# A change to a kernel

A Trainium2 kernel in Tile. Each change is traced through the code before it is run; then its result is given, and at the end why.

## The inputs

From the reference program:

~~~python
D_MODEL = 1024
BATCH = 1
SEQ = 512
DEPTH = 1
PLE_DIM = 256
HEAD_DIM = 64
BRANCH_WIDTH = D_MODEL // 2
N_BRANCHES = 3
NSA_HEADS = BRANCH_WIDTH // HEAD_DIM
NSA_KV_GROUPS = 2
NSA_HPG = NSA_HEADS // NSA_KV_GROUPS
NSA_KV_WIDTH = NSA_KV_GROUPS * HEAD_DIM
NSA_GATE_WIDTH = 3 * NSA_HEADS
CMP_BLOCK = 32
CMP_STRIDE = 16
CMP_HIDDEN = 2 * HEAD_DIM
SEL_BLOCK = 64
SEL_TOPK = 16
WINDOW = 512
Q_BLOCK = 128
SG_GROUPS = 8
SG_CHUNK = 128
RWKV_HEADS = BRANCH_WIDTH // HEAD_DIM
DECAY_LORA = 64
AAA_LORA = 64
RK_SHIFT_WIDTH = 3 * BRANCH_WIDTH + DECAY_LORA + AAA_LORA
IN_SIZES = (BRANCH_WIDTH, 6 * NSA_KV_WIDTH, NSA_GATE_WIDTH, BRANCH_WIDTH,
            BRANCH_WIDTH, BRANCH_WIDTH, BRANCH_WIDTH,
            RK_SHIFT_WIDTH, BRANCH_WIDTH, N_BRANCHES * D_MODEL)
N_IN = 7 * BRANCH_WIDTH + 6 * NSA_KV_WIDTH + NSA_GATE_WIDTH + RK_SHIFT_WIDTH + N_BRANCHES * D_MODEL
NORM_EPS = 1e-6
LN_EPS = 1e-5
GN_EPS = 64e-5
MASK_NEG = -1e30
FORCE_BONUS = 1e4
~~~

The reference program's inputs, by name, type and shape:

~~~text
x: float32 [1, 512, 1024]
p: float32 [1, 1, 512, 256]
norm_g: float32 [1, 1024]
w_in: float32 [1, 1024, 9112]
cmp_w1: float32 [1, 2, 32, 64, 128]
cmp_w2: float32 [1, 2, 128, 64]
cmp_pe: float32 [1, 2, 32, 64]
sg_ln_g: float32 [1, 512]
sg_ln_b: float32 [1, 512]
sg_w: float32 [1, 8, 128, 128]
sg_b: float32 [1, 8, 128]
rk_mu: float32 [1, 1664]
rk_w0: float32 [1, 512]
rk_w2: float32 [1, 64, 512]
rk_a0: float32 [1, 512]
rk_a2: float32 [1, 64, 512]
rk_kk: float32 [1, 8, 64]
rk_ka: float32 [1, 8, 64]
rk_rk: float32 [1, 8, 64]
rk_lnx_g: float32 [1, 512]
rk_lnx_b: float32 [1, 512]
w_branch: float32 [1, 3, 512, 1024]
w_o: float32 [1, 1024, 1024]
ple_norm_g: float32 [1, 1024]
w_ple_gate: float32 [1, 1024, 1024]
w_ple_proj: float32 [1, 256, 1024]
final_norm_g: float32 [1024]
~~~

## The kernel

This version passes the check below. Parts that the changes do not touch are left out, as marked.

~~~python
import math
from contextlib import ExitStack
import concourse.bass as bass
import concourse.tile as tile
from concourse import mybir
from concourse.masks import make_identity
from concourse._compat import with_exitstack
F32 = mybir.dt.float32
R = mybir.dt.float32r
BF = mybir.dt.bfloat16
AF = mybir.ActivationFunctionType
OP = mybir.AluOpType
AX = mybir.AxisListType
PSUM = bass.MemoryType.PSUM
NEG = -1e30
WE, NR, NH, NL = 560, 4, 5, 5
NG = 4
XL = "GV"
XB = 4
XP = 3
KL = "V"
KCA = 3
BS = 3
BO = 1
BP = 2
PS = "VVSG"
ATT = (3, 2, 1, 0)
HOLD = (-1,) * 10 + (1, 2, 3, 4, 5, 6)
CH = {("nz", 3): 7, ("nz", 2): 5}
LV = (("su", 0), ("su", 1), ("sv", 0), ("sv", 1))
LA = 1
C0 = math.exp(-0.5)
O_NQ, O_NKC, O_NVC, O_NKS, O_NVS, O_NKW, O_NVW = 0, 512, 640, 768, 896, 1024, 1152
O_NZ, O_SU, O_SV, O_SZ, O_RS, O_RZ, O_MG = 1304, 1816, 2328, 2840, 3352, 5016, 5528
def f(ap):
    return ap.bitcast(F32)
@with_exitstack
def hybrid_kernel(ctx, tc, x, p, norm_g, w_in, cmp_w1, cmp_w2, cmp_pe, sg_ln_g, sg_ln_b, sg_w, sg_b,
# ... lines 39 to 41 left out
    V, S, G, PE, SY = nc.vector, nc.scalar, nc.gpsimd, nc.tensor, nc.sync
# ... lines 43 to 45 left out
    const = ctx.enter_context(tc.tile_pool(name="const", bufs=1))
    wp = ctx.enter_context(tc.tile_pool(name="wp", bufs=2))
    kp_ctx = ExitStack()
    keep = kp_ctx.enter_context(tc.tile_pool(name="keep", bufs=1))
    pmm = ctx.enter_context(tc.tile_pool(name="pmm", bufs=2, space=PSUM))
    def mm(o, a, b, start, stop, **kw):
        return PE.matmul(o, a, b, start=start, stop=stop, **kw).ins
    ph_ = {"l": V}
    def wload(segs, nk):
        n = sum(s[2] for s in segs)
        m = nk * n
        raw = wp.tile([128, WE], F32, tag="wr", name="wr", bufs=NR)
        h = wp.tile([128, WE], R, tag="wh", name="wh", bufs=NH)
        l = wp.tile([128, WE], R, tag="wl", name="wl", bufs=NL)
# ... lines 60 to 64 left out
        S.copy(h[:, :m], raw[:, :m])
        ph_["l"].tensor_tensor(l[:, :m], raw[:, :m], f(h[:, :m]), OP.subtract)
        return (h[:, :m].rearrange("p (k n) -> p k n", n=n), l[:, :m].rearrange("p (k n) -> p k n", n=n))
    def wparts(segs, nk):
        per = WE // sum(s[2] for s in segs)
        hs, ls = [], []
        for k0 in range(0, nk, per):
            kn = min(per, nk - k0)
            h, l = wload([(w, c0, cn, k0) for w, c0, cn in segs], kn)
            for k in range(kn):
                hs.append(h[:, k, :])
                ls.append(l[:, k, :])
        return hs, ls
    ident = const.tile([128, 128], F32, name="ident")
    make_identity(nc, ident)
    identb = const.tile([128, 128], BF, name="identb")
    V.tensor_copy(identb, ident)
    trib = const.tile([128, 128], BF, name="trib")
    G.memset(trib, 0.0)
    G.affine_select(out=trib, in_=trib, pattern=[[-1, 128]], compare_op=OP.is_ge, fill=NEG, base=0,
                    channel_multiplier=1)
    cmask = const.tile([128, 4, 32], BF, name="cmask")
    G.memset(cmask, 0.0)
    G.affine_select(out=cmask, in_=cmask, pattern=[[128, 4], [-16, 32]], compare_op=OP.is_ge, fill=NEG,
                    base=-31, channel_multiplier=1)
    rowm = const.tile([128, 1], F32, name="rowm")
    G.memset(rowm, 1.0)
    G.affine_select(out=rowm, in_=rowm, pattern=[[0, 1]], compare_op=OP.is_ge, fill=0.0, base=-31,
                    channel_multiplier=1)
    gmask = const.tile([128, 2, 64], BF, name="gmask")
# ... lines 95 to 99 left out
    smask = const.tile([128, 8, 64], BF, name="smask")
    G.memset(smask, 1.0)
    G.memset(smask[:, :, 0:1], 0.0)
    tri = const.tile([128, 128], BF, name="tri")
    G.memset(tri, 1.0)
    G.affine_select(out=tri, in_=tri, pattern=[[1, 128]], compare_op=OP.is_ge, fill=0.0, base=0,
                    channel_multiplier=-1)
    mhalf = const.tile([128, 32], F32, name="mhalf")
    G.memset(mhalf, -0.5)
    bones = const.tile([128, 128], BF, name="bones")
# ... lines 110 to 112 left out
    hind = const.tile([128, 4, 8], F32, name="hind")
# ... lines 114 to 117 left out
    ng8 = const.tile([8, 128], F32, name="ng8")
    ngp = const.tile([128, 8], F32, name="ngp")
    par = const.tile([128, 128], F32, name="par")
    pcol = {}
    def pc(nm, i=0, n=1):
        return par[:, pcol[nm] + i:pcol[nm] + i + n]
    hp_ctx = ExitStack()
    hp = hp_ctx.enter_context(tc.tile_pool(name="hp", bufs=1, side="right"))
    hH = hp.tile([128, 8, 512], R, name="hH")
    hL = hp.tile([128, 8, 512], R, name="hL")
    def fm_block(c0, n, evac, w=None, srcH=None, srcL=None, nk=8, pool=None):
        hs, ls = wparts([(w_in if w is None else w, c0, n)], nk)
        sH, sL = (hH, hL) if srcH is None else (srcH, srcL)
        ps = pmm.tile([128, 512], F32, tag="mm", name="mm_ps")
        for k in range(nk):
            mm(ps[:n], hs[k], sH[:, k, :], k == 0, False)
            mm(ps[:n], hs[k], sL[:, k, :], False, False)
            mm(ps[:n], ls[k], sH[:, k, :], False, k == nk - 1)
        evac(ps)
    def tm_chunk(segs, srcH, srcL, nk, evac):
        n = sum(s[2] for s in segs)
        hs, ls = wparts(segs, nk)
        for t in range(4):
            ts = slice(t * 128, (t + 1) * 128)
            ps = pmm.tile([128, 512], F32, tag="mm", name="mm_ps")
            for k in range(nk):
                mm(ps[:, :n], srcH[:, k, ts], hs[k], k == 0, False)
                mm(ps[:, :n], srcH[:, k, ts], ls[k], False, False)
                mm(ps[:, :n], srcL[:, k, ts], hs[k], False, k == nk - 1)
            evac(t, ps)
    hcp = []
    xp_ctx = ExitStack()
    xp = xp_ctx.enter_context(tc.tile_pool(name="xp", bufs=1))
    xps = xp_ctx.enter_context(tc.tile_pool(name="xps", bufs=XP, space=PSUM))
    xs_ = xp.tile([128, 4, 1024], F32, name="xs_")
    ssx = xp.tile([128, 4], F32, name="ssx")
    rsx = xp.tile([128, 4], F32, name="rsx")
# ... lines 155 to 158 left out
    pw = pw_ctx.enter_context(tc.tile_pool(name="pw", bufs=1, side="right"))
    prow = pw.tile([128, 128], F32, name="prow")
    G.memset(prow, 0.0)
    row = 0
# ... lines 163 to 179 left out
    for nm, w in (("su", 512), ("sv", 512), ("sz", 512), ("rz", 512), ("nz", 512), ("y1", 512), ("sg", 512)):
        dr[nm] = tc.dram_tile([NG * 128 if nm == "sg" else 512, w], F32, name="dr_" + nm)
    ng_ps = xps.tile([128, 8], F32, tag="par", name="ng_ps", bufs=1)
    PE.transpose(ng_ps, ng8, ident[0:8, 0:8])
    V.tensor_copy(ngp, ng_ps)
    for t in range(4):
        ts = slice(t * 128, (t + 1) * 128)
        sqj = xp.tile([128, 1024], F32, tag="sqj", name="sqj", bufs=2)
        S.activation(sqj, xs_[:, t, :], AF.Square, accum_out=ssx[:, t:t + 1])
# ... lines 189 to 191 left out
        for a in range(2):
            ks = slice(4 * a, 4 * a + 4)
            ps = xps.tile([128, 4, 128], F32, tag="xt", name="xt_ps")
            for k in range(4):
                PE.transpose(ps[:, k, :], xs_[:, t, (4 * a + k) * 128:(4 * a + k + 1) * 128], ident)
            tg = xp.tile([128, 4, 128], F32, tag="tg", name="tg", bufs=XB)
            V.tensor_tensor(tg, ps, ngp[:, 4 * a:4 * a + 4].unsqueeze(2).to_broadcast([128, 4, 128]), OP.mult)
            hcp.append(S.copy(hH[:, ks, ts], tg).ins)
            (V if XL[a] == "V" else G).tensor_tensor(hL[:, ks, ts], tg, f(hH[:, ks, ts]), OP.subtract)
    xp_ctx.close()
    AR = keep.tile([128, 2, 4, 512], F32, name="AR")
    kt_, rt = AR[:, 0], AR[:, 1]
    vt = keep.tile([128, 4, 512], F32, name="vt")
    ph_["l"] = V if KL == "V" else G
    st_ctx = ExitStack()
    stp = st_ctx.enter_context(tc.tile_pool(name="stp", bufs=2))
    kcst = const.tile([128, 2, 2, 32], R, name="kcst")
    vcst = const.tile([128, 2, 128], R, name="vcst")
    hm = const.tile([128, 4], F32, name="hm")
    G.memset(hm, 0.0)
    for hh in range(4):
        G.memset(hm[32 * hh:32 * hh + 32, hh:hh + 1], 1.0)
    cp_ctx = ExitStack()
    cpp = cp_ctx.enter_context(tc.tile_pool(name="cpp", bufs=1))
    cps = cp_ctx.enter_context(tc.tile_pool(name="cps", bufs=1, space=PSUM))
    kc2 = cpp.tile([128, 2, 2, 512], F32, name="kc2")
    G.memset(kc2[64:128, :, :, 496:512], 0.0)
    with tc.issue_after(hcp[KCA]):
        wkc = [wparts([(w_in, O_NKC + 128 * kv, 128)], 8) for kv in range(2)]
    for half in range(2):
        c0 = half * 256
        for kv in range(2):
            hs, ls = wkc[kv]
            ps = pmm.tile([128, 512], F32, tag="mm", name="mm_ps")
            for k in range(8):
                mm(ps[:, :256], hs[k], hH[:, k, c0:c0 + 256], k == 0, False)
                mm(ps[:, :256], hs[k], hL[:, k, c0:c0 + 256], False, False)
                mm(ps[:, :256], ls[k], hH[:, k, c0:c0 + 256], False, k == 7)
            sh = 16 if half else 0
            with tc.issue_after(hcp[-1]):
                for g in range(2):
# ... lines 233 to 236 left out
    pp_ps = cps.tile([128, 128], F32, tag="par", name="par_ps")
# ... lines 238 to 240 left out
    hw = const.tile([128, 3, 4], F32, name="hw")
    V.tensor_scalar(hw[:, 0, :], pc("w0", 0, 4), 0.5, None, op0=OP.mult)
    V.tensor_scalar(hw[:, 1, :], pc("a0", 0, 4), 0.5, None, op0=OP.mult)
    V.tensor_scalar(hw[:, 2, :], pc("ka", 0, 4), 0.5, None, op0=OP.mult)
    omu = const.tile([128, 13], F32, name="omu")
    V.tensor_scalar(omu, pc("mu", 0, 13), -1.0, 1.0, op0=OP.mult, op1=OP.add)
    kam = const.tile([128, 4], F32, name="kam")
    V.tensor_scalar(kam, hw[:, 2, :], -1.0, 1.0, op0=OP.mult, op1=OP.add)
    ph_["l"] = G
    w2t = cpp.tile([128, 2, 128], F32, name="w2t")
# ... lines 251 to 254 left out
    for kv in range(2):
        w1t = cpp.tile([128, 16, 128], F32, tag="w1t", name="w1t", bufs=2)
        for lh in range(2):
            SY.dma_start(w1t[lh * 64:lh * 64 + 64], cmp_w1[0, kv, lh * 16:lh * 16 + 16].rearrange("l d h -> d l h"))
        blk = cpp.tile([128, 16, 64], F32, tag="blk", name="blk", bufs=2)
        src = kc2[:, kv].rearrange("p g (n l) -> p l (g n)", l=16)
        V.tensor_tensor(blk, src, pc("pe", kv * 16, 16).unsqueeze(2).to_broadcast([128, 16, 64]), OP.add)
        w1.append(w1t)
        bl.append(blk)
    hid = cps.tile([128, 128], F32, tag="hid", name="hid")
    for l in range(16):
        for kv in range(2):
            mm(hid[kv * 64:kv * 64 + 64], bl[kv][:, l, :], w1[kv][:, l, :], l == 0, l == 15, skip_group_check=True)
    th = cpp.tile([128, 128], F32, tag="th", name="th")
    S.activation(th, hid, AF.Tanh, scale=0.5)
    V.scalar_tensor_tensor(th, th, 1.0, hid, op0=OP.add, op1=OP.mult)
    slp2 = cps.tile([128, 128], F32, tag="slp", name="slp")
    PE.transpose(slp2, th, ident)
    for kv in range(2):
        slp = slp2[:, kv * 64:kv * 64 + 64]
        sl = cpp.tile([128, 2, 4, 32], F32, tag=f"sl{kv}", name="sl")
        if kv == 0:
            sl = sl[:, 0, 0:2, :].rearrange("p g n -> p (g n)")
            V.tensor_copy(sl, slp)
            pk = cps.tile([128, 64], F32, tag="pk", name="pk")
            mm(pk, w2t[:, 0, :], sl, True, True)
            pk2 = pk.rearrange("p (g n) -> p g n", g=2)
            S.activation(kcst[:, :, 0, :], pk2, AF.Copy, scale=0.5)
            V.scalar_tensor_tensor(kcst[:, :, 1, :], pk2, 0.5, f(kcst[:, :, 0, :]), op0=OP.mult, op1=OP.subtract)
        else:
            V.tensor_copy(sl, slp.rearrange("p (g n) -> p g n", g=2).unsqueeze(2).to_broadcast([128, 2, 4, 32]))
            for g in range(2):
                pk = cps.tile([128, 64], F32, tag="pk", name="pk")
                mm(pk, sl[:, g].rearrange("p a n -> p (a n)"), w2t[:, 1, 0:64], True, True)
                S.activation(vcst[:, g, 0:64], pk, AF.Copy, scale=0.5)
                V.scalar_tensor_tensor(vcst[:, g, 64:128], pk, 0.5, f(vcst[:, g, 0:64]),
                                       op0=OP.mult, op1=OP.subtract)
    sh_ctx = ExitStack()
    shp = sh_ctx.enter_context(tc.tile_pool(name="shp", bufs=1, side="right"))
    wla = shp.tile([128, 512], F32, name="wla")
    Sb = [shp.tile([128, 513], F32, name=f"Sb{i}") for i in range(2)]
    for i in range(2):
        G.memset(Sb[i][:, 0:1], 0.0)
    nsb = [0]
    def rs_block(b):
        def ev_s(ps):
            sb = Sb[nsb[0] % 2]
            nsb[0] += 1
            S.activation(sb[:, 1:513], ps, AF.Copy, scale=pc("mu", b))
            o = (rt, kt_, vt)[b // 4][:, b % 4, :] if b < 12 else wla
            V.scalar_tensor_tensor(o, ps, omu[:, b:b + 1], sb[:, 0:512], op0=OP.mult, op1=OP.add)
        fm_block(O_RS + 128 * b, 128, ev_s)
# ... lines 307 to 310 left out
    rp = rk_ctx.enter_context(tc.tile_pool(name="rp", bufs=1))
    Gt = rp.tile([128, 2, 4, 8, 2, 64], F32, name="Gt")
    SV = rp.tile([128, 8, 2, 4, 64], F32, name="SV")
    BKt = rp.tile([128, 8, 4, 2, 64], F32, name="BKt")
    Dt = rp.tile([128, 4, 8], F32, name="Dt")
# ... lines 316 to 318 left out
    pr = pr_ctx.enter_context(tc.tile_pool(name="pr", bufs=1))
    rps = pr_ctx.enter_context(tc.tile_pool(name="rps", bufs=1, space=PSUM))
    w2H = pr.tile([128, 2, 512], R, name="w2H")
    w2L = pr.tile([128, 2, 512], R, name="w2L")
    wlS = pr.tile([128, 2, 512], R, name="wlS")
    wtan = S.activation(wla[0:64], wla[0:64], AF.Tanh).ins
    for i, src in ((0, rk_w2), (1, rk_a2)):
        a, o = (slice(0, 64), slice(64, 128)) if i == 0 else (slice(64, 128), slice(0, 64))
        w2r = pr.tile([128, 520], F32, tag="t", name="w2r", bufs=9)
        SY.dma_start(w2r[0:64, 0:512], src[0])
        SY.dma_start(w2r[64:128, 0:512], src[0])
        with tc.issue_after(wtan):
            S.copy(w2H[:, i, :], w2r[:, 0:512])
        V.tensor_tensor(w2L[:, i, :], w2r[:, 0:512], f(w2H[:, i, :]), OP.subtract)
        S.copy(wlS[a, i, :], wla[a])
        V.tensor_tensor(wlS[o, i, :], wla[a], f(wlS[a, i, :]), OP.subtract)
    ss_ps = rps.tile([128, 4, 8], F32, tag="g", name="ss_ps", bufs=2)
    sqs = []
    for q in range(4):
        sq = pr.tile([128, 520], F32, tag="t", name="sq", bufs=9)
        S.activation(sq[:, 0:512], kt_[:, q, :], AF.Square, scale=pc("kk", q))
        sqs.append(sq)
    for t in range(4):
        for q in range(4):
            for u in range(2):
                mm(ss_ps[u * 64:u * 64 + 64, t, :], sqs[q][:, t * 128 + u * 64:t * 128 + u * 64 + 64], hind[:, q, :],
                   q == 0, q == 3, skip_group_check=True)
    rin = pr.tile([128, 4, 8], F32, name="rin")
    V.tensor_scalar(rin, ss_ps, 1e-24, None, op0=OP.max)
    G.tensor_tensor(rin, rin, mhalf.rearrange("p (a b) -> p a b", b=8), OP.pow)
    hi = pr.tile([128, 4, 128], R, name="hi")
    rT = pr.tile([128, 512], R, name="rT")
    V.memset(f(hi), 0.0)
    V.memset(f(rT), 0.0)
    hi_ps = rps.tile([8, 4, 128], F32, tag="g", name="hi_ps", bufs=2)
# ... lines 354 to 357 left out
    rT_ps = rps.tile([8, 512], F32, tag="g", name="rT_ps", bufs=2)
    for t in range(4):
        PE.transpose(rT_ps[:, t * 128:(t + 1) * 128], rin[:, t, :], ident)
    S.copy(rT[0:8], rT_ps)
    V.tensor_tensor(rT[32:40], rT_ps, f(rT[0:8]), OP.subtract)
    for q in range(4):
        rs_block(q)
        rs_block(8 + q)
        ps = rps.tile([128, 4, 128], F32, tag="y0", name="v_ps")
# ... lines 367 to 371 left out
        def tl(nm, shape=(128, 520)):
            a = pr.tile([128, 520], F32, tag="t", name=nm, bufs=9)
            return a[:, 0:512] if shape[1] == 520 else a.rearrange("p (c t) -> p c t", t=65)
        zw = rps.tile([128, 512], F32, tag="ch", name="zw", bufs=2)
        mm(zw, w2H[:, 0, q * 128:(q + 1) * 128], wlS[:, 0, :], True, False)
        mm(zw, w2L[:, 0, q * 128:(q + 1) * 128], wlS[:, 0, :], False, True)
        sig = tl("sig")
        S.activation(sig, zw, AF.Tanh, scale=0.5, bias=hw[:, 0, q:q + 1])
        V.tensor_scalar(sig, sig, 0.5, 0.5, op0=OP.mult, op1=OP.add)
# ... lines 381 to 387 left out
        S.activation(E2, cum, AF.Exp, scale=C0)
        G.tensor_copy(Dt[:, q, :], E1[:, :, 64])
        za = rps.tile([128, 512], F32, tag="ch", name="za", bufs=2)
        mm(za, w2H[:, 1, q * 128:(q + 1) * 128], wlS[:, 1, :], True, False)
        mm(za, w2L[:, 1, q * 128:(q + 1) * 128], wlS[:, 1, :], False, True)
        ta = tl("ta")
        S.activation(ta, za, AF.Tanh, scale=0.5, bias=hw[:, 1, q:q + 1])
        m1 = tl("m1")
        V.tensor_scalar(m1, ta, hw[:, 2, q:q + 1], kam[:, q:q + 1], op0=OP.mult, op1=OP.add)
        V.tensor_scalar(ta, ta, 0.5, 0.5, op0=OP.mult, op1=OP.add)
        ri = rps.tile([128, 512], F32, tag="ch", name="ri", bufs=2)
        mm(ri, hi[:, q, :], rT, True, True)
        kkn = tl("kkn")
        V.scalar_tensor_tensor(kkn, kt_[:, q, :], pc("kk", q), ri, op0=OP.mult, op1=OP.mult)
        V.tensor_tensor(m1, kt_[:, q, :], m1, OP.mult)
        v3 = lambda a: a.rearrange("p (c t) -> p c t", t=64)
        V.scalar_tensor_tensor(v3(kt_[:, q, :]), v3(kkn), -1.0, E1[:, :, 0:64], op0=OP.mult, op1=OP.mult)
        V.tensor_tensor(kkn, kkn, ta, OP.mult)
        bk = pr.tile([128, 8, 3, 64], F32, tag="bk", name="bk")
# ... lines 407 to 411 left out
        bor = pr.tile([128, 128], F32, tag="bor", name="bor")
        V.tensor_scalar(bor, bones, pc("rk", q), None, op0=OP.mult)
        bo = rps.tile([128, 512], F32, tag="g", name="bo", bufs=2)
        mm(bo, bor, m1, True, True)
        V.tensor_tensor(vt[:, q, :], bo, vt[:, q, :], OP.mult)
        for c0 in (0, 4):
            gps = [rps.tile([128, 4, 2, 64], F32, tag="g", name="g_ps", bufs=2) for e in range(2)]
            for c in range(c0, c0 + 4):
                cs = slice(c * 64, c * 64 + 64)
                for e in range(2):
                    r0 = e * 64
                    st = bk[r0:r0 + 64, c, e:e + 2, :].rearrange("p s t -> p (s t)")
                    mm(gps[e][:, c - c0], st, AR[r0:r0 + 64, :, q, cs], True, True)
            for e in range(2):
                V.tensor_tensor(Gt[:, e, q, c0:c0 + 4], gps[e],
                                gmask.unsqueeze(1).to_broadcast([128, 4, 2, 64]), OP.mult)
        for c0 in (0, 4):
            ps = rps.tile([128, 4, 128], F32, tag="y1", name="bk_ps")
# ... lines 430 to 437 left out
    iv = ch_ctx.enter_context(tc.tile_pool(name="iv", bufs=1))
    rps = ch_ctx.enter_context(tc.tile_pool(name="rps2", bufs=1, space=PSUM))
    XT = iv.tile([128, 32, 64], F32, name="XT")
    G.memset(XT, 0.0)
    iv_ctx = ExitStack()
    iv1 = iv_ctx.enter_context(tc.tile_pool(name="iv1", bufs=1))
    Ml = iv1.tile([128, 32, 32], F32, name="Ml")
    Xl = iv1.tile([128, 32, 32], F32, name="Xl")
    tmp = iv1.tile([128, 1024], F32, name="itmp")
    Dg = tmp.rearrange("p (q c t) -> p q c t", q=4, c=8)
    for Q, cp in enumerate((S.copy, G.tensor_copy, V.tensor_copy, S.copy)):
        rs = slice(32 * Q, 32 * Q + 32)
        cp(Dg[rs], Gt[rs, Q // 2, :, :, 0, 32 * (Q % 2):32 * (Q % 2) + 32])
    X11 = tmp.rearrange("p (a b) -> p a b", b=32)
# ... lines 452 to 466 left out
    iv_ps = [rps.tile([128, 16, 32], F32, tag=f"y{a}", name="iv_ps") for a in range(2)]
# ... lines 468 to 487 left out
    for c in range(8):
        cs = slice(c * 64, c * 64 + 64)
        u = c % 2
        if u == 0:
            Yp = [rps.tile([128, 2, 2, 64], F32, tag=f"y{a}", name="Yp") for a in range(2)]
        r_ps = rps.tile([128, 4, 64], F32, tag="ch", name="r_ps", bufs=2)
# ... lines 494 to 500 left out
        r_sb = iv.tile([128, 4, 64], F32, tag="r_sb", name="r_sb", bufs=2)
        S.copy(r_sb, r_ps)
        u_ps = rps.tile([128, 4, 64], F32, tag="ch", name="u_ps", bufs=2)
        for q in range(4):
            for e in range(2):
                mm(u_ps[own[e], q, :], XT[own[e], q * 8 + c, :], r_sb[own[e], q, :], True, True)
        V.tensor_copy(SV[own[0], c, 0], u_ps[own[0]])
        S.copy(SV[own[1], c, 1], u_ps[own[1]])
        if c < 7:
            s_ps = rps.tile([128, 4, 64], F32, tag="ch", name="st_ps", bufs=2)
            for q in range(4):
                for e in range(2):
                    mm(s_ps[own[e], q, :], BKt[:, c, q, e, :], SV[:, c, e, q, :], True, True)
            tn = iv.tile([128, 4, 64], F32, tag="tn", name="tn", bufs=2)
            dbc = Dt[:, :, c:c + 1].to_broadcast([128, 4, 64])
            if c == 0:
                V.tensor_tensor(tn, s_ps, dbc, OP.mult)
            else:
                V.tensor_tensor(tn, s_ps, sn, OP.add)
                V.tensor_tensor(tn, tn, dbc, OP.mult)
# ... lines 521 to 523 left out
        for e in range(2):
            for q in range(4):
                last = mm(Yp[e][own[q % 2], u, q // 2, :], Gt[:, e, q, c, 1, :], SV[:, c, e, q, :], False,
                          q >= 2, skip_group_check=True)
        canch.append(last)
        if u == 1:
            t = c // 2
            ts = slice(t * 128, (t + 1) * 128)
            mu = iv.tile([128, 2, 2, 2], F32, tag="mu", name="mu", bufs=2)
            yc = iv.tile([128, 2, 2, 2, 64], F32, tag="yc", name="yc", bufs=2)
# ... lines 534 to 536 left out
            for e in range(2):
                V.tensor_tensor(yc[:, :, :, e, :], Yp[e],
                                mu[:, :, :, e].unsqueeze(3).to_broadcast([128, 2, 2, 64]), OP.subtract)
            ycf = yc.rearrange("p a k e i -> p a (k e) i")
            ysq = iv.tile([128, 2, 4, 64], F32, tag="ysq", name="ysq", bufs=1)
            S.activation(ysq, ycf, AF.Square)
            va = iv.tile([128, 2, 4], F32, tag="va", name="va", bufs=2)
            V.tensor_reduce(va, ysq, axis=AX.X, op=OP.add)
            V.tensor_scalar(va, va, 1.0 / 64, 64e-5, op0=OP.mult, op1=OP.add)
            G.tensor_tensor(va, va, mhalf[:, 0:8].rearrange("p (a b) -> p a b", b=4), OP.pow)
            V.tensor_tensor(ycf, ycf, va.unsqueeze(3).to_broadcast([128, 2, 4, 64]), OP.mult)
            ps = rps.tile([128, 2, 2, 2, 64], F32, tag="g", name="yt_ps")
            for a in range(2):
# ... lines 550 to 552 left out
            for q in range(4):
                vq = vt[:, q, ts].rearrange("p (a t) -> p a t", a=2)
                V.scalar_tensor_tensor(vq, ps[:, :, q // 2, q % 2, :], pc("lnx_g", q), vq, op0=OP.mult, op1=OP.add)
    for nm, off in (("su", O_SU), ("sv", O_SV)):
        for hf in range(2):
            ph_["l"] = V if (nm, hf) in LV else G
            def ev_t(t, ps, nm=nm, hf=hf):
                st = stp.tile([128, 512], F32, tag="st", name="st")
                if nm == "sz":
                    S.activation(st[:, 0:256], ps[:, 0:256], AF.Tanh, scale=0.5)
                    V.scalar_tensor_tensor(st[:, 0:256], st[:, 0:256], 1.0, ps[:, 0:256], op0=OP.add, op1=OP.mult)
                else:
                    S.copy(st[:, 0:256], ps[:, 0:256])
                SY.dma_start(dr[nm][t * 128:(t + 1) * 128, hf * 256:hf * 256 + 256], st[:, 0:256])
            tm_chunk([(w_in, off + 256 * hf, 256)], hH, hL, 8, ev_t)
    for m in range(NG):
        ph_["l"] = V if m < 3 else G
        def ev_m(ps, m=m):
            st = stp.tile([128, 512], F32, tag="st", name="st")
            S.activation(st, ps, AF.Tanh, scale=0.5)
            SY.dma_start(dr["sg"][m * 128:(m + 1) * 128, :], st)
# ... lines 574 to 578 left out
    for nm, off in (("sz", O_SZ),):
        for hf in range(2):
            def ev_t(t, ps, nm=nm, hf=hf):
                st = stp.tile([128, 512], F32, tag="st", name="st")
                if nm == "sz":
                    S.activation(st[:, 0:256], ps[:, 0:256], AF.Tanh, scale=0.5)
                    V.scalar_tensor_tensor(st[:, 0:256], st[:, 0:256], 1.0, ps[:, 0:256], op0=OP.add, op1=OP.mult)
                else:
                    S.copy(st[:, 0:256], ps[:, 0:256])
                SY.dma_start(dr[nm][t * 128:(t + 1) * 128, hf * 256:hf * 256 + 256], st[:, 0:256])
# ... lines 589 to 591 left out
    sp = sg_ctx.enter_context(tc.tile_pool(name="sp", bufs=2))
    z0 = sp.tile([128, 512], F32, tag="z", name="z0", bufs=1)
    z3 = sp.tile([128, 512], F32, tag="z3", name="z3", bufs=1)
    lng = sp.tile([128, 512], F32, tag="lng", name="lng", bufs=1)
    lnb = sp.tile([128, 512], F32, tag="lnb", name="lnb", bufs=1)
    SY.dma_start(lng, sg_ln_g.to_broadcast([128, 512]))
    SY.dma_start(lnb, sg_ln_b.to_broadcast([128, 512]))
    us = sp.tile([128, 4, 512], F32, tag="us", name="us", bufs=1)
    wsT = sp.tile([128, 8, 128], F32, tag="wsT", name="wsT", bufs=1)
    for a in range(2):
        wsr = us[:, a].rearrange("p (g t) -> p g t", g=4)
        SY.dma_start(wsr, sg_w[0, 4 * a:4 * a + 4].rearrange("g t s -> t g s"))
        ps = rps.tile([128, 4, 128], F32, tag="s", name="ws_ps")
        for g in range(4):
            PE.transpose(ps[:, g, :], wsr[:, g, :], ident)
        V.tensor_tensor(wsT[:, 4 * a:4 * a + 4, :], ps, tri.unsqueeze(1).to_broadcast([128, 4, 128]), OP.mult)
    vn = sp.tile([128, 4, 512], F32, tag="vn", name="vn", bufs=1)
    mv = sp.tile([128, 4, 2], F32, tag="mv", name="mv", bufs=1)
    for t in range(4):
        rows = slice(t * 128, (t + 1) * 128)
        SY.dma_start(us[:, t, :], dr["su"][rows, :])
        SY.dma_start(vn[:, t, :], dr["sv"][rows, :])
        bs = sp.tile([128, 6], F32, tag="bs", name="bs", bufs=1)
# ... lines 615 to 617 left out
    rs4 = sp.tile([128, 4], F32, tag="rs4", name="rs4", bufs=1)
    V.tensor_scalar(rs4, mv[:, :, 1], 1e-5, None, op0=OP.add)
    G.tensor_tensor(rs4, rs4, mhalf[:, 0:4], OP.pow)
    for t in range(4):
        with tc.issue_after(vanch[LA + 1 + t // 2]):
            V.tensor_scalar(vn[:, t, :], vn[:, t, :], mv[:, t, 0:1], rs4[:, t:t + 1], op0=OP.subtract, op1=OP.mult)
            V.tensor_tensor(vn[:, t, :], vn[:, t, :], lng, OP.mult)
            V.tensor_tensor(vn[:, t, :], vn[:, t, :], lnb, OP.add)
    for g in range(8):
        ps = rps.tile([128, 4, 64], F32, tag="s", name="mx_ps")
        mm(ps, wsT[:, g, :], vn[:, :, g * 64:g * 64 + 64], True, True)
        V.scalar_tensor_tensor(us[:, :, g * 64:g * 64 + 64], ps, pc("sg_b", g), us[:, :, g * 64:g * 64 + 64],
                               op0=OP.add, op1=OP.mult)
    for t in range(4):
        rows = slice(t * 128, (t + 1) * 128)
        zs = (z0, lng, lnb, z3)[t]
        SY.dma_start(zs, dr["sz"][rows, :])
        with tc.issue_after(vanch[6]):
            V.tensor_tensor(us[:, t, :], us[:, t, :], zs, OP.mult)
    for q in range(4):
        ps = rps.tile([128, 512], F32, tag="s", name="ut_ps")
# ... lines 639 to 643 left out
    for nm, off in (("rz", O_RZ), ("nz", O_NZ)):
        for q in range(4):
            def ev_z(ps, nm=nm, q=q):
                st = stp.tile([128, 512], F32, tag="st", name="st")
                S.activation(st, ps, AF.Tanh, scale=0.5)
                V.scalar_tensor_tensor(st, st, 1.0, ps, op0=OP.add, op1=OP.mult)
                SY.dma_start(dr[nm][q * 128:(q + 1) * 128, :], st)
# ... lines 651 to 659 left out
    yp = yp_ctx.enter_context(tc.tile_pool(name="yp", bufs=2, side="right"))
    nsaY = yp.tile([128, 4, 512], F32, name="nsaY", bufs=1)
    def ytiles():
        return (yp.tile([128, 4, 512], R, tag="ysH", name="ysH"), yp.tile([128, 4, 512], R, tag="ysL", name="ysL"))
    def split(h, l, src, sc):
        S.activation(h, src, AF.Copy, scale=sc)
        V.scalar_tensor_tensor(l, src, sc, f(h), op0=OP.mult, op1=OP.subtract)
    nsa_ctx = ExitStack()
    nsa = nsa_ctx.enter_context(tc.tile_pool(name="nsa", bufs=1, side="right"))
    qst = nsa.tile([128, 4, 2, 512], R, name="qst")
    kst = [nsa.tile([128, 2, 2, 512], R, name=f"kst{b}") for b in range(2)]
    vst = nsa.tile([128, 4, 2, 2, 128], R, name="vst")
    nanch = []
    gate = nsa.tile([128, 4, 24], F32, name="gate")
    def ev_v(t, ps):
        pv = ps[:, 0:256].rearrange("p (b g d) -> p b g d", b=2, g=2)
        S.copy(vst[:, t, :, :, 0:64], pv)
        V.tensor_tensor(vst[:, t, :, :, 64:128], pv, f(vst[:, t, :, :, 0:64]), OP.subtract)
        a_ = S.activation(gate[:, t, :], ps[:, 256:280], AF.Tanh, scale=0.5).ins
        nanch.append((a_, V.tensor_scalar(gate[:, t, :], gate[:, t, :], 0.5, 0.5, op0=OP.mult, op1=OP.add).ins))
    tm_chunk([(w_in, O_NVS, 128), (w_in, O_NVW, 152)], hH, hL, 8, ev_v)
    ph_["l"] = V
    for q in range(4):
        def ev_q(ps, q=q):
            S.activation(qst[0:64, q, 0, :], ps[0:64], AF.Copy, scale=0.125)
            a_ = S.activation(qst[64:128, q, 1, :], ps[64:128], AF.Copy, scale=0.125).ins
            V.scalar_tensor_tensor(qst[64:128, q, 0, :], ps[0:64], 0.125, f(qst[0:64, q, 0, :]),
                                   op0=OP.mult, op1=OP.subtract)
            nanch.append((a_, V.scalar_tensor_tensor(qst[0:64, q, 1, :], ps[64:128], 0.125, f(qst[64:128, q, 1, :]),
                                                     op0=OP.mult, op1=OP.subtract).ins))
        fm_block(O_NQ + 128 * q, 128, ev_q)
    for b in range(2):
        def ev_k(ps, b=b):
            K = kst[b]
            for g in range(2):
                a, o = (slice(0, 64), slice(64, 128)) if g == 0 else (slice(64, 128), slice(0, 64))
                S.copy(K[a, g, 0, :], ps[a])
                S.copy(K[o, g, 0, :], ps[a])
                V.tensor_tensor(K[a, g, 1, :], ps[a], f(K[a, g, 0, :]), OP.subtract)
                V.tensor_tensor(K[o, g, 1, :], ps[a], f(K[a, g, 0, :]), OP.subtract)
        fm_block((O_NKS, O_NKW)[b], 128, ev_k)
    zp_ctx = ExitStack()
    zp = zp_ctx.enter_context(tc.tile_pool(name="zp", bufs=4))
    y1H, y1L = ytiles()
    for q in range(4):
        zs = zp.tile([128, 512], F32, tag="z", name="zs")
# ... lines 706 to 709 left out
    for q in range(4):
        zs = zp.tile([128, 512], F32, tag="z", name="zs")
        SY.dma_start(zs, dr["rz"][q * 128:(q + 1) * 128, :])
        with tc.issue_after(nanch[4 + q // 2][0]), tc.issue_after(nanch[4 + q // 2][1]):
            V.scalar_tensor_tensor(vt[:, q, :], vt[:, q, :], pc("lnx_b", q), zs, op0=OP.add, op1=OP.mult)
            split(y2H[:, q, :], y2L[:, q, :], vt[:, q, :], 0.5)
    zp_ctx.close()
    kp_ctx.close()
    ph_["l"] = G
    gp = ctx.enter_context(tc.tile_pool(name="gp", bufs=2))
    macc = gp.tile([128, 8, 512], F32, name="macc", bufs=1)
    def merge(b, yH, yL, first, fin, after=()):
        for m in range(8):
          with ExitStack() as es:
            if m < len(after) and after[m] is not None:
                es.enter_context(tc.issue_after(after[m]))
            sg = gp.tile([128, 512], F32, tag="sg", name="sg")
            if b == 1 and m < NG:
                SY.dma_start(sg, dr["sg"][m * 128:(m + 1) * 128, :])
            else:
                fm_block(O_MG + b * 1024 + m * 128, 128, lambda ps: S.activation(sg, ps, AF.Tanh, scale=0.5))
            def ev_b(ps):
                if first:
                    V.scalar_tensor_tensor(macc[:, m, :], sg, 1.0, ps, op0=OP.add, op1=OP.mult)
                else:
                    V.scalar_tensor_tensor(sg, sg, 1.0, ps, op0=OP.add, op1=OP.mult)
                    (V if b == 0 and m == 7 else G).tensor_tensor(macc[:, m, :], macc[:, m, :], sg, OP.add)
                fin(m)
            fm_block(m * 128, 128, ev_b, w_branch[b], yH, yL, 4)
    at_ctx = ExitStack()
    ap_ = at_ctx.enter_context(tc.tile_pool(name="att", bufs=2, side="right"))
    aps = at_ctx.enter_context(tc.tile_pool(name="aps", bufs=1, space=PSUM))
    anch = []
    for i in ATT:
        isl = slice(i * 128, (i + 1) * 128)
        W = (i + 1) * 128
        sc = aps.tile([128, 8, 64], F32, tag="pt", name="sc_c", bufs=BP)
        for h in range(8):
            mm(sc[:, h, :], qst[:, h // 2, h % 2, isl], kcst[:, h // 4].rearrange("p a n -> p (a n)"), True, True)
        pcm = ap_.tile([128, 8, 32], F32, tag="pcm", name="pcm")
        mx8 = ap_.tile([128, 8], F32, tag="mx8", name="mx8")
        sm8 = ap_.tile([128, 8], F32, tag="sm8", name="sm8")
        V.tensor_tensor(pcm, sc[:, :, 0:32], cmask[:, i:i + 1, :].to_broadcast([128, 8, 32]), OP.add)
        V.tensor_tensor(pcm, sc[:, :, 32:64], pcm, OP.add)
        V.tensor_reduce(mx8, pcm, axis=AX.X, op=OP.max)
        V.tensor_tensor(pcm, pcm, mx8.unsqueeze(2).to_broadcast([128, 8, 32]), OP.subtract)
        S.activation(pcm, pcm, AF.Exp)
        V.tensor_reduce(sm8, pcm, axis=AX.X, op=OP.add)
        V.reciprocal(sm8, sm8)
        gv = gate[:, i, :].rearrange("p (h b) -> p b h", b=3)
        if i == 0:
            V.scalar_tensor_tensor(sm8, sm8, rowm, gv[:, 0, :], op0=OP.mult, op1=OP.mult)
        else:
            V.tensor_tensor(sm8, sm8, gv[:, 0, :], OP.mult)
        V.tensor_tensor(pcm, pcm, sm8.unsqueeze(2).to_broadcast([128, 8, 32]), OP.mult)
        for g in range(2):
            o_ps = aps.tile([128, 512], F32, tag="o", name="o_ps", bufs=BO)
            pc_ps = aps.tile([128, 128], F32, tag="pt", name="pc_ps", bufs=BP)
            PE.transpose(pc_ps, pcm[:, 4 * g:4 * g + 4, :].rearrange("p h n -> p (h n)"), ident)
            pd = ap_.tile([128, 4, 128], F32, tag="pd", name="pd", bufs=1)
            ph = ap_.tile([128, 512], R, tag="ph", name="ph", bufs=3)
            pl = ap_.tile([128, 512], R, tag="pl", name="pl", bufs=3)
            V.tensor_tensor(pd, pc_ps.unsqueeze(1).to_broadcast([128, 4, 128]),
                            hm.unsqueeze(2).to_broadcast([128, 4, 128]), OP.mult)
            pd2 = pd.rearrange("p h t -> p (h t)")
            S.copy(ph, pd2)
            V.tensor_tensor(pl, pd2, f(ph), OP.subtract)
            mm(o_ps, vcst[:, g, :], ph, True, False)
            mm(o_ps[0:64], vcst[:, g, 0:64], pl, False, False)
            for b in range(2):
                P = ap_.tile([128, 4, 512], F32, tag="P", name="P")
                mx = ap_.tile([128, 4], F32, tag="mx", name="mx")
                sm = ap_.tile([128, 4], F32, tag="sm", name="sm")
                for hh in range(4):
                    h = g * 4 + hh
                    s_ps = aps.tile([128, 512], F32, tag="s", name="s_ps", bufs=BS)
                    qs = qst[:, h // 2, h % 2, isl]
                    mm(s_ps[:, :W], qs, kst[b][:, g, 0, :W], True, False)
                    mm(s_ps[:, :W], qs, kst[b][:, g, 1, :W], False, False)
                    mm(s_ps[:, i * 128:W], identb, trib, False, True)
                    V.tensor_reduce(mx[:, hh:hh + 1], s_ps[:, :W], axis=AX.X, op=OP.max, negate=True)
                    S.activation(P[:, hh, :W], s_ps[:, :W], AF.Exp, bias=mx[:, hh:hh + 1],
                                 accum_out=sm[:, hh:hh + 1])
                V.reciprocal(sm, sm)
                V.tensor_tensor(sm, sm, gv[:, 1 + b, g * 4:g * 4 + 4], OP.mult)
                for hh in range(4):
                    if PS[hh] == "S":
                        S.activation(P[:, hh, :W], P[:, hh, :W], AF.Copy, scale=sm[:, hh:hh + 1])
                    else:
                        (G if PS[hh] == "G" else V).tensor_scalar(P[:, hh, :W], P[:, hh, :W], sm[:, hh:hh + 1],
                                                                  None, op0=OP.mult)
                for kt in range(i + 1):
                    p_ps = aps.tile([128, 512], F32, tag="pt", name="p_ps", bufs=BP)
                    for hh in range(4):
                        PE.transpose(p_ps[:, hh * 128:hh * 128 + 128], P[:, hh, kt * 128:kt * 128 + 128], ident)
                    ph = ap_.tile([128, 512], R, tag="ph", name="ph", bufs=3)
                    pl = ap_.tile([128, 512], R, tag="pl", name="pl", bufs=3)
                    S.copy(ph, p_ps)
                    V.tensor_tensor(pl, p_ps, f(ph), OP.subtract)
                    mm(o_ps[0:64], vst[:, kt, b, g, 0:64], pl, False, False)
                    last = mm(o_ps, vst[:, kt, b, g, :], ph, False, b == 1 and kt == i)
            anch.append(last)
            ot = ap_.tile([64, 512], F32, tag="ot", name="ot", bufs=1)
            S.copy(ot, o_ps[64:128])
            o4 = o_ps.rearrange("p (a e t) -> p a e t", a=2, e=2)
            t4 = ot.rearrange("p (a e t) -> p a e t", a=2, e=2)
            for e in range(2):
                V.tensor_tensor(nsaY[e * 64:e * 64 + 64, 2 * g:2 * g + 2, isl], o4[0:64, :, e, :], t4[:, :, e, :],
                                OP.add)
    at_ctx.close()
    nsa_ctx.close()
    hold = [None if h < 0 else anch[h] for h in HOLD]
    merge(1, y1H, y1L, True, lambda m: None, hold[:8])
    merge(2, y2H, y2L, False, lambda m: None, hold[8:])
    y0H, y0L = ytiles()
    for q in range(4):
# ... lines 826 to 829 left out
    mp = ctx.enter_context(tc.tile_pool(name="mp", bufs=1))
    mH = mp.tile([128, 8, 512], R, name="mH")
    mL = mp.tile([128, 8, 512], R, name="mL")
    ep = ctx.enter_context(tc.tile_pool(name="ep", bufs=1))
    x1 = ep.tile([128, 4, 1024], F32, name="x1")
    pp = ep.tile([128, 4, 1024], F32, name="pp")
    fg = ep.tile([128, 1024], F32, name="fg")
    for t in range(4):
        S.dma_start(x1[:, t, :], x[t * 128:(t + 1) * 128, :])
    S.dma_start(fg, final_norm_g.unsqueeze(0).to_broadcast([128, 1024]))
    def fin(m):
        split(mH[:, m, :], mL[:, m, :], macc[:, m, :], 0.5)
    merge(0, y0H, y0L, False, fin)
    yp_ctx.close()
    hp_ctx.close()
    eps = ctx.enter_context(tc.tile_pool(name="eps", bufs=2, space=PSUM))
    e2 = ctx.enter_context(tc.tile_pool(name="e2", bufs=1, side="right"))
    for cc in range(4):
        def ev_o(t, ps, cc=cc):
            V.tensor_tensor(x1[:, t, cc * 256:cc * 256 + 256], ps[:, 0:256], x1[:, t, cc * 256:cc * 256 + 256],
                            OP.add)
        tm_chunk([(w_o, cc * 256, 256)], mH, mL, 8, ev_o)
    hT2 = e2.tile([128, 8, 512], R, name="hT2")
    lT2 = e2.tile([128, 8, 512], R, name="lT2")
    s1 = e2.tile([128, 4], F32, name="s1")
    s2 = e2.tile([128, 4, 4], F32, name="s2")
    s3 = e2.tile([128, 4], F32, name="s3")
    for t in range(4):
        ts = slice(t * 128, (t + 1) * 128)
        sqj = e2.tile([128, 1024], F32, tag="sqj", name="sqj")
        S.activation(sqj, x1[:, t, :], AF.Square, accum_out=s1[:, t:t + 1])
# ... lines 861 to 863 left out
        for a in range(2):
            ps = eps.tile([128, 4, 128], F32, tag="tp", name="x1_ps")
            for k in range(4):
                PE.transpose(ps[:, k, :], x1[:, t, (4 * a + k) * 128:(4 * a + k + 1) * 128], ident)
            tg = e2.tile([128, 4, 128], F32, tag="tg", name="tg", bufs=2)
            V.tensor_tensor(tg, ps, pc("ple_g", 4 * a, 4).unsqueeze(2).to_broadcast([128, 4, 128]), OP.mult)
            S.copy(hT2[:, 4 * a:4 * a + 4, ts], tg)
            V.tensor_tensor(lT2[:, 4 * a:4 * a + 4, ts], tg, f(hT2[:, 4 * a:4 * a + 4, ts]), OP.subtract)
    pt = e2.tile([128, 4, 256], F32, name="pt")
    SY.dma_start(pt, p.rearrange("(t q) d -> q t d", q=128))
    pH = e2.tile([128, 2, 512], R, name="pH")
    pL = e2.tile([128, 2, 512], R, name="pL")
    for k in range(2):
        ps = eps.tile([128, 512], F32, tag="pt", name="pt_ps")
        for t in range(4):
            PE.transpose(ps[:, t * 128:(t + 1) * 128], pt[:, t, k * 128:(k + 1) * 128], ident)
        S.copy(pH[:, k, :], ps)
        V.tensor_tensor(pL[:, k, :], ps, f(pH[:, k, :]), OP.subtract)
    for cc in range(2):
        tm_chunk([(w_pp, cc * 512, 512)], pH, pL, 2,
                 lambda t, ps, cc=cc: S.activation(pp[:, t, cc * 512:cc * 512 + 512], ps, AF.Copy, scale=0.5))
    fins = []
    def out_scale(t, gt, s3t):
        S.activation(x1[:, t, 0:512], x1[:, t, 0:512], AF.Copy, scale=s3t)
        SY.dma_start(out[t * 128:(t + 1) * 128, 0:512], x1[:, t, 0:512])
        V.tensor_scalar(x1[:, t, 512:768], x1[:, t, 512:768], s3t, None, op0=OP.mult)
        V.tensor_scalar(x1[:, t, 768:1024], gt, s3t, None, op0=OP.mult)
        SY.dma_start(out[t * 128:(t + 1) * 128, 512:1024], x1[:, t, 512:1024])
    for cc in range(4):
        cs = slice(cc * 256, cc * 256 + 256)
        def ev_g(t, ps, cc=cc, cs=cs):
            gt = e2.tile([128, 256], F32, tag="gt", name="gt", bufs=3)
# ... lines 896 to 898 left out
            sq = e2.tile([128, 256], F32, tag="sq", name="sq", bufs=2)
# ... lines 900 to 905 left out
            if cc == 3:
# ... lines 907 to 913 left out
                if t == 2:
                    fins.append((t, gt, s3t))
                else:
                    out_scale(t, gt, s3t)
        tm_chunk([(w_pg, cc * 256, 256)], hT2, lT2, 8, ev_g)
_INS = ['x', 'p', 'norm_g', 'w_in', 'cmp_w1', 'cmp_w2', 'cmp_pe', 'sg_ln_g', 'sg_ln_b', 'sg_w', 'sg_b',
        'rk_mu', 'rk_w0', 'rk_w2', 'rk_a0', 'rk_a2', 'rk_kk', 'rk_ka', 'rk_rk', 'rk_lnx_g', 'rk_lnx_b',
        'w_branch', 'w_o', 'ple_norm_g', 'w_ple_gate', 'w_ple_proj', 'final_norm_g']
_OUT_SHAPE = (1, 512, 1024)
def kernel(**inputs):
    import numpy as np
    import concourse.bacc as bacc
    from concourse.bass_utils import run_bass_kernel_spmd
    nc = bacc.Bacc("TRN2", target_bir_lowering=False, num_devices=1)
    arrays, args = {}, []
    for name in _INS:
        a = np.ascontiguousarray(inputs[name])
        arrays[f"in_{name}_dram"] = a
        args.append(nc.dram_tensor(f"in_{name}_dram", a.shape, mybir.dt.from_np(a.dtype),
                                   kind="ExternalInput").ap())
    args.append(nc.dram_tensor("out_0_dram", _OUT_SHAPE, F32, kind="ExternalOutput").ap())
    with tile.TileContext(nc, schedule_with_timeline_sim=True) as tc:
        hybrid_kernel(tc, *args)
    r = run_bass_kernel_spmd(nc, [arrays], core_ids=[0])
    return r.results[0]["out_0_dram"]
~~~

## The check

Each version is built for the chip and then run in the instruction-level simulator with its race detector on. The run must end, and the outputs must be finite and agree with the reference within bounds. A version can fail by a data race, a semaphore race, a deadlock, NaN or inf, wrong values, a read of memory that it has not written, or a refusal by the build. The simulator fills memory that was never written with NaN and refuses most reads of bytes that still belong to an earlier tile. Tile gives a tile its slot at its first write; tiles of one tag take their slots in the order in which the code first writes them, while other ready work may be reordered; a deadlock over slots is found when the kernel is built. The race detector takes semaphore waits and drains, with what follows from them, as order. Queue order serves between TensorE's matmuls and transposes, except in the row-tile case below; on another engine it does not order a compute instruction's write after an earlier compute instruction's read, whatever the distance. It also counts as data races, when nothing orders them, two engines on one PSUM bank and 32-partition quadrant, reads included; two matmuls from different row tiles of one tiling mode into one bank and quadrant; and two Pool instructions in which different Q7 cores both read or both write the same 16 partitions, the cores being counted from each operand's start partition. A wait on an engine's compute instruction covers its earlier compute instructions. Most reads of SBUF or PSUM bytes last written under another tensor's name are refused, padding included.

## Change 1, to the kernel above

~~~diff
--- before.py
+++ after.py
@@ -207,10 +207,6 @@
     stp = st_ctx.enter_context(tc.tile_pool(name="stp", bufs=2))
     kcst = const.tile([128, 2, 2, 32], R, name="kcst")
     vcst = const.tile([128, 2, 128], R, name="vcst")
-    hm = const.tile([128, 4], F32, name="hm")
-    G.memset(hm, 0.0)
-    for hh in range(4):
-        G.memset(hm[32 * hh:32 * hh + 32, hh:hh + 1], 1.0)
     cp_ctx = ExitStack()
     cpp = cp_ctx.enter_context(tc.tile_pool(name="cpp", bufs=1))
     cps = cp_ctx.enter_context(tc.tile_pool(name="cps", bufs=1, space=PSUM))
@@ -766,16 +762,15 @@
             o_ps = aps.tile([128, 512], F32, tag="o", name="o_ps", bufs=BO)
             pc_ps = aps.tile([128, 128], F32, tag="pt", name="pc_ps", bufs=BP)
             PE.transpose(pc_ps, pcm[:, 4 * g:4 * g + 4, :].rearrange("p h n -> p (h n)"), ident)
-            pd = ap_.tile([128, 4, 128], F32, tag="pd", name="pd", bufs=1)
-            ph = ap_.tile([128, 512], R, tag="ph", name="ph", bufs=3)
-            pl = ap_.tile([128, 512], R, tag="pl", name="pl", bufs=3)
-            V.tensor_tensor(pd, pc_ps.unsqueeze(1).to_broadcast([128, 4, 128]),
-                            hm.unsqueeze(2).to_broadcast([128, 4, 128]), OP.mult)
-            pd2 = pd.rearrange("p h t -> p (h t)")
-            S.copy(ph, pd2)
-            V.tensor_tensor(pl, pd2, f(ph), OP.subtract)
-            mm(o_ps, vcst[:, g, :], ph, True, False)
-            mm(o_ps[0:64], vcst[:, g, 0:64], pl, False, False)
+            pch = ap_.tile([128, 128], R, tag="pch", name="pch")
+            pcl = ap_.tile([128, 128], R, tag="pcl", name="pcl")
+            S.copy(pch, pc_ps)
+            V.tensor_tensor(pcl, pc_ps, f(pch), OP.subtract)
+            def cmp_values():
+                for hh in range(4):
+                    r, o = slice(32 * hh, 32 * hh + 32), slice(128 * hh, 128 * hh + 128)
+                    mm(o_ps[:, o], vcst[r, g, :], pch[r], False, False, skip_group_check=True)
+                    mm(o_ps[0:64, o], vcst[r, g, 0:64], pcl[r], False, False, skip_group_check=True)
             for b in range(2):
                 P = ap_.tile([128, 4, 512], F32, tag="P", name="P")
                 mx = ap_.tile([128, 4], F32, tag="mx", name="mx")
@@ -806,8 +801,13 @@
                     pl = ap_.tile([128, 512], R, tag="pl", name="pl", bufs=3)
                     S.copy(ph, p_ps)
                     V.tensor_tensor(pl, p_ps, f(ph), OP.subtract)
-                    mm(o_ps[0:64], vst[:, kt, b, g, 0:64], pl, False, False)
-                    last = mm(o_ps, vst[:, kt, b, g, :], ph, False, b == 1 and kt == i)
+                    if b == 0 and kt == 0:
+                        mm(o_ps, vst[:, kt, b, g, :], ph, True, False)
+                        mm(o_ps[0:64], vst[:, kt, b, g, 0:64], pl, False, False)
+                        cmp_values()
+                    else:
+                        mm(o_ps[0:64], vst[:, kt, b, g, 0:64], pl, False, False)
+                        last = mm(o_ps, vst[:, kt, b, g, :], ph, False, b == 1 and kt == i)
             anch.append(last)
             ot = ap_.tile([64, 512], F32, tag="ot", name="ot", bufs=1)
             S.copy(ot, o_ps[64:128])
~~~

### Trace

1. The hunks, in order.
- Hunk 1 removes the const tile `hm` [128,4] and its five GpSimd memsets.
- Hunk 2 removes `pd`, the first `ph`/`pl` pair and the two 128-row matmuls into `o_ps` (tag "o", `BO = 1`, [128,512] fp32, one PSUM bank). It adds `pch` and `pcl` ([128,128] float32r, pool `att`, bufs=2) and `cmp_values`, eight matmuls on 32-partition slices of `vcst`, `pch` and `pcl`.
- Hunk 3 moves `start=True` onto the matmul at `b == 0 and kt == 0`, puts the full-width matmul first there, and calls `cmp_values()` after the pair.

2. Removal of `hm`. Its only printed reader was the `V.tensor_tensor(pd, ...)` that hunk 2 deletes. The memsets wrote `hm` alone. Nothing else loses an order.

3. Who writes the new names? `PE.transpose(pc_ps, pcm[:, 4*g:4*g+4, :]...)` fills all of `pc_ps` [128,128]: partition 32·hh+n holds head hh, block n, and the column is the token. `S.copy(pch, pc_ps)` writes all of `pch`. `V.tensor_tensor(pcl, pc_ps, f(pch), OP.subtract)` has one PSUM input and one SBUF input, both starting at partition 0, and writes all of `pcl`. ScalarE and VectorE both read the bank of `pc_ps`, but the VectorE instruction also reads `pch`, so it waits for the ScalarE copy. Both tiles are complete before `cmp_values` reads them. Space shrinks: `pd` at 2 KiB per partition goes, and 2 × 2 × 512 B = 2 KiB comes.

4. Slots. `pc_ps` (tag "pt", `BP = 2`) is released after the two copies, as early as before. `pch` and `pcl` stay live until `cmp_values` at b=0, kt=0 of the same g. With two slots, g=1 can write its pair while g=0's is pending, and the third pair waits for g=0's matmuls, which need only g=0's `P`, `ph` and `pl`. `o_ps` now takes its slot later, at the kt=0 matmul, which waits for the previous group's `S.copy(ot, ...)` and `nsaY` adds. Those depend on that group's matmuls and, since `ot` has `bufs=1`, on the adds of the group before it. No cycle forms.

5. Is the arithmetic unchanged? `vcst[:, g]` comes from `sl[:, g]` broadcast over four copies, so partition 32·a+n holds block n for every a. Before, `hm` zeroed all but rows 32·hh..32·hh+31 for columns 128·hh..128·hh+127. Now the contraction runs over those 32 rows directly:
- hh=0: rows 0:32, columns 0:128
- hh=1: rows 32:64, columns 128:256
- hh=2: rows 64:96, columns 256:384
- hh=3: rows 96:128, columns 384:512

`vcst[r, g, :]` is [32,128] and `pch[r]` is [32,128], giving output [128,128]. `vcst[r, g, 0:64]` gives output [64,128] on partitions 0:64. The terms hi·hi, lo·hi and hi·lo match the old pair. Shapes and sums agree.

6. Accumulation flags, i=3, g=0. At b=0, kt=0, `mm(o_ps, vst[:, 0, 0, 0, :], ph, True, False)` writes 128 partitions × 512 columns. The Trainium skill's page "PSUM — Partial Sum Buffer" states that such a first matmul clears the written-bits of the bank on the quadrants it writes and sets them for its own columns, so every bit of the bank ends up set. The `pl` matmul and the eight `cmp_values` matmuls carry `start=False` and add. Trips kt=1..3 of b=0 and kt=0..3 of b=1 take the `else` branch, and `stop` falls on b=1, kt=3. For i=0, b=0 has only kt=0, and b=1, kt=0 takes `else`, so `last` is assigned before `anch.append(last)` with `stop=True`. Executed in issue order, the values are right.

7. Are the sliced operands legal? In each new matmul both operands start at the same partition 32·hh. The Trainium skill's page "TensorE: Matmul & The Clock Gate" ties the row tile to the operands' start partition and allows 0, 32, 64 and 96, and the outputs start at PSUM partition 0, column tile 0. Whether float32r operands may be issued on a 32-row tile, the Trainium skill does not say. A refusal by the build cannot be shown from the printed lines and remains a possibility.

8. Neighbours on TensorE, first call (i=3, g=0). The sequence after the two 128-row matmuls:
- A0: row tile 0, `o_ps[:, 0:128]`, quadrants 0–3
- B0: row tile 0, `o_ps[0:64, 0:128]`, quadrants 0–1
- A1: row tile 32, `o_ps[:, 128:256]`, quadrants 0–3
- B1: row tile 32, `o_ps[0:64, 128:256]`
- A2, B2 from row tile 64, then A3, B3 from row tile 96

`o_ps` is 512 × 4 B = 2048 B per partition, exactly one bank, so all eight write the same bank. A0, A1, A2 and A3 share one tiling mode (32 rows, 128 columns) and differ in row tile. B0 to B3 share another mode (32 rows, 64 columns) and likewise differ in row tile. A0 and A1 overlap in all four quadrants. B0 and B1 overlap in quadrants 0 and 1. The columns are disjoint, but the unit of collision is the bank and quadrant.

9. What orders A0 before A1? Tile gives two TensorE instructions on one bank queue order only. The tensor engine page says matmuls start and end in program order, but also that matmuls in distinct row groups run concurrently, a few nanoseconds apart. The PSUM page warns that different row tiles must not access one bank together, that software has to synchronise them, and that the chip raised the collision error in this case. The check withholds queue order across row tiles. Semaphore waits in the sequence: A0 waits on `pch` from ScalarE and B0 on `pcl` from VectorE, both produced before any of these matmuls. A1 reads `pch` and `vcst`. No instruction of another engine sits between A0 and A1 that waits on A0 and is waited on by A1. `skip_group_check=True` concerns the group check and adds no wait. The pair is unordered.

10. Contrast with the existing row-tiled code. The `gps` matmuls read `r0 = e * 64` and write `gps[e]`, a separate tile per row tile. The `u_ps[own[e], q, :]` matmuls appear to pair each row tile with its own output partitions, though the definition of `own` is left out. The old attention code contracted over all 128 rows through the `hm` mask, so it used no row tile. The new code separates the row tiles neither by bank nor by quadrant.

11. Weighing. Steps 2 to 6 find written operands, no slot cycle and correct sums. Step 7 leaves a build refusal possible but unsupported by any printed line. Steps 8 and 9 find matmuls from different row tiles of one tiling mode writing one bank and the same quadrants with only queue order between them. This occurs on every schedule, at the first `cmp_values()` call. The forecast is that the race detector reports a data race on `o_ps` between `mm(o_ps[:, 0:128], vcst[0:32, ...])` and `mm(o_ps[:, 128:256], vcst[32:64, ...])`.

Verdict before the run: it fails with a data race (chance of passing: 7 in 100).

### Result

The version failed with a data race.

~~~text
PsumBankConflict: PSUM bank conflict (core 0): PE WRITE(o_ps_4129) and the earlier PE WRITE(o_ps_4129) both use PSUM bank 4, partitions 0-31, and nothing orders them: the earlier instruction is PE instruction #2335 and engine PE is only synchronized with PE instructions through #2322. PSUM collision: two Tensor Engine matmuls from different row tiles (stationary operands at SBUF partitions 0 and 32, tiling mode 32x128) write the same PSUM bank quadrant (partitions 0-63 and 0-127) without ordering. The PE array runs different row tiles of one tiling mode concurrently; on trn2 this is NRT error 1004 (PSUM_COLLISION) at 4 or more fp32 columns per matmul and silently wrong sums at 1-2 columns.
Prior Instruction I-4181 :  PE Matmult out=[dt.float32@o_ps_4129_set:[[512, 64], [1, 128]]] in=[dt.float32r@pcl_4133_set:[[128, 32], [1, 128]], dt.float32r@vcst_254_set:[[256, 32], [1, 64]]] start_tensor_calc=False stop_tensor_calc=False tile_size=(32, 64) tile_position=(0, 0) 
Current Instruction I-4182 :  PE Matmult out=[dt.float32@o_ps_4129_set+128:[[512, 128], [1, 128]]] in=[dt.float32r@pch_4132_set+4096:[[128, 32], [1, 128]], dt.float32r@vcst_254_set+8192:[[256, 32], [1, 128]]] start_tensor_calc=False stop_tensor_calc=False tile_size=(32, 128) tile_position=(32, 0) 
~~~

## Trying a fix

Steps 8 and 9 found this fault. In the message, the earlier PE instruction #2335, I-4181, is B0 (`pcl`, `tile_position=(0, 0)`); the current I-4182 is A1 (`pch`, `tile_position=(32, 0)`). Both write `o_ps_4129` in bank 4. The repair keeps every head on row tile 0.

~~~diff
--- before.py
+++ after.py
@@ -761,15 +761,14 @@
         for g in range(2):
             o_ps = aps.tile([128, 512], F32, tag="o", name="o_ps", bufs=BO)
-            pc_ps = aps.tile([128, 128], F32, tag="pt", name="pc_ps", bufs=BP)
-            PE.transpose(pc_ps, pcm[:, 4 * g:4 * g + 4, :].rearrange("p h n -> p (h n)"), ident)
-            pch = ap_.tile([128, 128], R, tag="pch", name="pch")
-            pcl = ap_.tile([128, 128], R, tag="pcl", name="pcl")
+            pc_ps = aps.tile([32, 512], F32, tag="pt", name="pc_ps", bufs=BP)
+            for hh in range(4):
+                PE.transpose(pc_ps[:, hh * 128:hh * 128 + 128], pcm[:, 4 * g + hh, :], ident)
+            pch = ap_.tile([32, 512], R, tag="ph", name="pch", bufs=3)
+            pcl = ap_.tile([32, 512], R, tag="pl", name="pcl", bufs=3)
             S.copy(pch, pc_ps)
             V.tensor_tensor(pcl, pc_ps, f(pch), OP.subtract)
             def cmp_values():
-                for hh in range(4):
-                    r, o = slice(32 * hh, 32 * hh + 32), slice(128 * hh, 128 * hh + 128)
-                    mm(o_ps[:, o], vcst[r, g, :], pch[r], False, False, skip_group_check=True)
-                    mm(o_ps[0:64, o], vcst[r, g, 0:64], pcl[r], False, False, skip_group_check=True)
+                mm(o_ps, vcst[0:32, g, :], pch, False, False)
+                mm(o_ps[0:64], vcst[0:32, g, 0:64], pcl, False, False)
             for b in range(2):
                 P = ap_.tile([128, 4, 512], F32, tag="P", name="P")
~~~

Four transposes put the heads side by side on partitions 0 to 31, as `rT_ps` does, so both compressed matmuls use row tile 0 and no second 32-row tile touches `o_ps`. The failing run had already passed A0 and B0 behind 128-row matmuls. Sharing the `ph` and `pl` slots adds no SBUF, and `cmp_values` frees its pair after trip 0, so three slots form no cycle. The remaining risk is the later return to 128 rows. Chance of passing: 88 in 100.

The patched version passed the check.

The run confirms that the build takes 32-row matmuls over 512 columns and that the return to 128 rows draws no conflict. The patched version was not run on a chip. The patch cures the fault and adds no wait between row tiles. It gives up the single transpose and the separate `pch` and `pcl` buffers, which now take turns with `ph` and `pl`. In the printed lines, no matmul reads partitions 32 to 127 of `vcst` any more.

## Why change 1 failed

The rule is the PSUM page's, as in step 9: different row tiles of one tiling mode must not write one bank and quadrant together without synchronisation, and disjoint columns do not help. Before the change, the `hm` mask kept the contraction on all 128 rows, so no second row tile wrote `o_ps`. A chip would be harmed: that page reports error 1004 from 4 fp32 columns up, and these matmuls write 128 (not run).

The trace in hindsight. Steps 8 and 9 decided it.

Step 8, "B0 to B3 share another mode", does not match the message, which pairs B0 with A1 under mode 32x128. Step 11 therefore named the wrong pair, though A0 against A1 is likely unordered too. Step 3, "Space shrinks", is false for pool `att`: 2048 B go and 2048 B come. Step 4's "as early as before" does not follow from the code: `pc_ps` had one reader, and now has two, the second of which waits for the first.

The failing run settles step 7: the build accepted float32r on 32-row tiles. Step 10 rested on the left-out `own` and said so. The patched version's pass bears out step 6's placing of `start=True`; step 5's sums over the rows from 32 up stay untested, since the matmuls of that version read only `vcst[0:32]`. No second fault showed.

To carry over. When a change issues matmuls on partition slices of their operands, list each matmul's row tile, bank and output quadrants. Two row tiles of one tiling mode that share a bank and quadrant need an explicit order, even with disjoint columns and different output widths.
